# A change to a kernel

A Trainium2 kernel in Tile for eight cores. Each change is traced through the code before it is run; then its result is given, and at the end why.

## The inputs

From the reference program:

~~~python
D_MODEL = 1024
BATCH = 1
SEQ = 1024
DEPTH = 1
D_PLE = 256
CONV_WIDTH = 4
NORM_EPS = 1e-6
RG_WIDTH = D_MODEL // 2
RG_BLOCKS = 8
RG_BLOCK = RG_WIDTH // RG_BLOCKS
RG_C = 8.0
GDN_HEADS = 8
GDN_DK = 128
GDN_DV = 128
GDN_KEY = GDN_HEADS * GDN_DK
GDN_VAL = GDN_HEADS * GDN_DV
GDN_CHUNK = 64
S5_WIDTH = D_MODEL // 2
S5_GROUP = 16
S5_GROUPS = S5_WIDTH // S5_GROUP
S5_STATE = 64
D_MIX = RG_WIDTH + GDN_VAL + S5_WIDTH
N_IN = 2 * RG_WIDTH + 2 * GDN_KEY + 2 * GDN_VAL + 2 * GDN_HEADS + 2 * S5_WIDTH
kernel_name = 'hymba_style_rglru_gdn_s5_hybrid'
_first_inputs = setup_float32
_narrow_inputs = setup_float32
~~~

The reference program's inputs, by name, type and shape, before any split over the cores:

~~~text
x: bfloat16 [1, 1024, 1024]
p: bfloat16 [1, 1, 1024, 256]
norm_g: bfloat16 [1, 1024]
w_in: bfloat16 [1, 1024, 6160]
rg_conv_w: bfloat16 [1, 4, 512]
rg_conv_b: bfloat16 [1, 512]
rg_w_a: bfloat16 [1, 8, 64, 64]
rg_b_a: bfloat16 [1, 512]
rg_w_x: bfloat16 [1, 8, 64, 64]
rg_b_x: bfloat16 [1, 512]
rg_lambda: bfloat16 [1, 512]
gdn_conv_w: bfloat16 [1, 4, 3072]
gdn_a_log: bfloat16 [1, 8]
gdn_dt_bias: bfloat16 [1, 8]
gdn_norm_g: bfloat16 [1, 128]
s5_a_re: bfloat16 [1, 32, 64]
s5_a_im: bfloat16 [1, 32, 64]
s5_b_re: bfloat16 [1, 32, 64, 16]
s5_b_im: bfloat16 [1, 32, 64, 16]
s5_c_re: bfloat16 [1, 32, 16, 64]
s5_c_im: bfloat16 [1, 32, 16, 64]
s5_d: bfloat16 [1, 512]
s5_log_dt: bfloat16 [1, 32]
s5_w_glu: bfloat16 [1, 512, 512]
s5_b_glu: bfloat16 [1, 512]
w_out: bfloat16 [1, 2048, 1024]
ple_norm_g: bfloat16 [1, 1024]
ple_w_gate: bfloat16 [1, 1024, 1024]
ple_w_proj: bfloat16 [1, 256, 1024]
final_norm_g: bfloat16 [1024]
~~~

## The kernel

This version passes the check below. Parts that the changes do not touch are left out, as marked.

~~~python
import numpy as np
import concourse.bass as bass
from concourse import mybir
from concourse.libnrt import PhysicalAddress, get_dma_mask_from_physical, physical_to_logical_core_id
from concourse.kernels.custom_comms.mesh import tile_mesh_allgather_device, tile_mesh_alltoall_device
F32 = mybir.dt.float32
BF = mybir.dt.bfloat16
FH = mybir.dt.float16
ACT = mybir.ActivationFunctionType
OP = mybir.AluOpType
ALL = [list(range(8))]
CORES = ("core_a", "core_b", "hbm")
EPS = 1e-6
TWO_PI = 6.283185
def input_shard_spec():
    c = CORES
    return {
        "p": (None, None, c, None),
        "rg_conv_w": (None, None, c),
        "rg_conv_b": (None, c),
        "rg_w_a": (None, c, None, None),
        "rg_b_a": (None, c),
# ... lines 23 to 36 left out
def _consts():
    P = np.arange(128)
# ... lines 39 to 59 left out
    E = np.zeros((128, 4, 240))
# ... lines 61 to 64 left out
    F = np.zeros((128, 8, 112))
# ... lines 66 to 75 left out
def _phys_table(node):
    return {physical_to_logical_core_id(k, node): k for k in range(128)}
def kernel(tc, ins, outs):
    nc = tc.nc
    V, S, G, T = nc.vector, nc.scalar, nc.gpsimd, nc.tensor
# ... lines 81 to 84 left out
    with (
        tc.tile_pool(name="cst", bufs=1) as cst,
        tc.tile_pool(name="wk", bufs=2) as wk,
        tc.psum_pool(name="ps", bufs=4) as pp,
    ):
        _n = [0]
        def sb(shape, dt, name, tag=None):
            return cst.tile(shape, dt, name=name, tag=tag or name)
        def wt(shape, dt, tag, bufs=2):
            _n[0] += 1
            return wk.tile(shape, dt, name=f"{tag}_{_n[0]}", tag=tag, bufs=bufs)
        def ps(shape, tag="pa"):
            _n[0] += 1
            return pp.tile(shape, F32, name=f"ps_{_n[0]}", tag=tag, bufs={"pa": 2, "pi": 2, "pb": 2, "pc": 2}[tag])
        def after(later, earlier):
            tc.add_manual_dep(
                later.ins, earlier.ins.name,
                mybir.DependencyInfo(mybir.DependencyClass.NoSync, mybir.DependencyReason.DATA),
            )
        with tc.block(schedule_with_timeline_sim=True):
            cc = sb([128, carr.shape[1]], FH, "cc")
            def C(name, a=0, b=None):
                o, w = coff[name]
                return cc[:, o + a : o + (w if b is None else b)]
            def bc(ap, shape):
                return ap.to_broadcast(shape)
# ... lines 111 to 130 left out
            w_glu = sb([128, 8, 512], BF, "w_glu")
            w_pj = sb([128, 2, 1024], BF, "w_pj")
            p_sb = sb([128, 256], BF, "p_sb")
            w_in = ins["w_in"][0].rearrange("(k p) n -> p k n", p=128)
            wo = ins["w_out"][0]
            gcw = ins["gdn_conv_w"][0]
            def w_load(eng, tile, dst, src, w):
                eng.dma_start(
                    out=tile[:, :, dst : dst + w], in_=w_in[:, :, bass.ds(pid * w + src, w)],
                    allow_slow_non_contiguous=True,
                )
            SY, AC, PL = nc.sync, nc.scalar, nc.gpsimd
# ... lines 143 to 169 left out
            SY.dma_start(out=cc[:, c0:], in_=cdram[:, c0:])
            for r in (slice(0, 64), slice(64, 128)):
                SY.dma_start(out=wax[r, 0:64], in_=ins["rg_w_a"][0, 0])
                SY.dma_start(out=wax[r, 64:128], in_=ins["rg_w_x"][0, 0])
# ... lines 174 to 179 left out
            V.memset(eulr[:], float(np.e))
            def rsqrt(out_ap, in_ap, mul, eps, tag):
                w = in_ap.shape[1]
                t_ = wt([128, w], F32, tag)
                G.tensor_scalar(out=t_[:], in0=in_ap, scalar1=float(mul), scalar2=float(eps), op0=OP.mult, op1=OP.add)
                G.tensor_tensor(out=out_ap, in0=t_[:], in1=expm[:, 0:w], op=OP.pow)
            ssx = sb([128, 2], F32, "ssx")
            junk = sb([128, 1024], BF, "junk", "kt")
            V.scalar_tensor_tensor(out=junk[:], in0=x_own[:], scalar=1.0, in1=x_own[:], op0=OP.mult, op1=OP.mult, accum_out=ssx[:, 0:1])
            epst = sb([128, 1], F32, "epst")
            V.memset(epst[:], EPS)
            S.activation(out=ssx[:, 1:2], in_=ssx[:, 0:1], func=ACT.Sqrt, scale=1.0 / 1024, bias=epst[:])
            V.reciprocal(out=ssx[:, 1:2], in_=ssx[:, 1:2])
            dgx = sb([128, 128], BF, "dgx")
            V.tensor_scalar(out=dgx[:], in0=ident, scalar1=ssx[:, 1:2], scalar2=None, op0=OP.mult)
            pcA = sb([128, 16], F32, "pcA")
            pt = ps([128, 16])
            T.matmul(pt[:], pA[:], C("ident", 0, 16)[0:16, :], start=True, stop=True)
            V.tensor_copy(pcA[:], pt[:])
            hno = [sb([128, 4, 128], BF, f"hno{i}") for i in range(2)]
            hn = [sb([128, 8, 4, 128], BF, f"hn{i}") for i in range(2)]
            for hh in range(2):
# ... lines 202 to 209 left out
                )
            def gate(dst, src):
                V.tensor_copy(dst, src)
            gate(w_sb[0:1, 0, 0:512:64], hno[1][0:1, 0, 0:8])
            for dst, src, w in ((256, 512, 64), (320, 5648, 64), (128, 3072, 128), (0, 1024, 128), (384, 4096, 128)):
                w_load(SY, w_sb, dst, src, w)
            gate(p_sb[0:1, 0:1], hno[1][0:1, 0, 0:1])
            gate(w_pj[0:1, 0, 0:1], hno[1][0:1, 0, 0:1])
            gate(w_glu[64:65, 0, 0:1], hno[1][64:65, 0, 0:1])
            gate(w_rs[0:1, 0, 0:1], hno[1][0:1, 0, 0:1])
            gate(w_rs[64:65, 0, 0:1], hno[1][64:65, 0, 0:1])
            gate(fgb[0:1, 0:1], hno[1][0:1, 0, 0:1])
            SY.dma_start(out=p_sb[:], in_=ins["p"][0, 0])
            SY.dma_start(out=w_pj[:], in_=ins["ple_w_proj"][0].rearrange("(k p) n -> p k n", p=128))
            SY.dma_start(out=w_glu[64:128], in_=ins["s5_w_glu"][0].rearrange("(k p) n -> p k n", p=64))
            SY.dma_start(out=w_rs[0:64], in_=wo[0:512].rearrange("(k p) n -> p k n", p=64))
# ... lines 226 to 228 left out
            pt = ps([128, 13])
            T.matmul(pt[:], pG[:], C("ident", 0, 13)[0:13, :], start=True, stop=True)
            V.tensor_copy(pcG[:], pt[:])
            pcS = sb([128, 16], F32, "pcS")
            pt = ps([128, 16], "pc")
            T.matmul(pt[:], pS[:], C("ident", 0, 16)[0:16, :], start=True, stop=True)
            V.tensor_copy(pcS[:], pt[:])
            pt = ps([128, 16], "pc")
            T.matmul(pt[64:128, :], pS[:, 0:64], C("ident", 0, 16)[0:16, :], start=True, stop=True)
            V.tensor_copy(pcS[64:128, 4:12], pt[64:128, 4:12])
            lg = sb([128, 2], F32, "lg")
            pt = ps([128, 2], "pc")
            for pr in range(2):
                T.matmul(pt[:, pr : pr + 1], C("sel", pr * 128, pr * 128 + 128)[0:4, :], ldt[:], start=True, stop=True)
# ... lines 243 to 252 left out
            trn = sb([128, 2], F32, "trn")
            V.scalar_tensor_tensor(out=trn[:], in0=aim, scalar=float(1 / (2 * np.pi)), in1=dt_[:], op0=OP.mult, op1=OP.mult)
            MAG = 12582912.0
            def frac(dst, src, shape, tag, bufs=2):
                r = wt(shape, F32, tag, bufs)
                V.tensor_scalar(out=r[:], in0=src, scalar1=MAG, scalar2=None, op0=OP.add)
                V.tensor_scalar(out=r[:], in0=r[:], scalar1=MAG, scalar2=None, op0=OP.subtract)
                V.tensor_tensor(out=dst, in0=src, in1=r[:], op=OP.subtract)
            frac(trn[:], trn[:], [128, 2], "fr2")
            phi = sb([128, 2], F32, "phi")
# ... lines 263 to 270 left out
            sct = sb([128, 2, 2, 137], F32, "sct")
            sinT, cosT = sct[:, 0, :, 0:128], sct[:, 1, :, 0:128]
            magj = sb([128, 2, 9], F32, "magj")
            for pr in range(2):
                S.activation(out=magj[:, pr, :], in_=C("jtab"), func=ACT.Exp, scale=red[:, pr : pr + 1])
            S.activation(out=sct[:], in_=ang[:], func=ACT.Sin, scale=TWO_PI)
            cT = sb([128, 2, 2, 16], F32, "cT")
            pt = ps([128, 4, 16], "pc")
            for i in range(2):
                for pr in range(2):
                    T.matmul(pt[:, i * 2 + pr, :], cs[:, i, 2 * pr : 2 * pr + 2, :], C("ident", 0, 16)[0:16, :], start=True, stop=True)
            V.tensor_copy(cT[:].rearrange("p a b c -> p (a b) c"), pt[:])
            dconv = sb([128, 12, 128], BF, "dconv")
            for i in (4, 5, 6, 7, 0, 1, 2, 3, 8, 9, 10, 11):
                V.tensor_scalar(out=dconv[:, i, :], in0=ident, scalar1=pcG[:, i : i + 1], scalar2=0.5 if i // 4 == 1 else 1.0, op0=OP.mult, op1=OP.mult)
            pw = ps([128, 512], "pb")
            for _ in range(4):
                T.matmul(pw[:], wmx[:, 0:128], wmx[:], start=True, stop=True)
            for _ in range(11):
                T.matmul(pw[:], hno[1][:, 0, :], hno[1][:].rearrange("p a b -> p (a b)"), start=True, stop=True)
            qkvT = sb([128, 3, 1027], BF, "qkvT")
            uT = sb([128, 1027], BF, "uT")
            V.memset(qkvT[:, :, 0:3], 0.0)
            V.memset(uT[:, 0:3], 0.0)
            sg2 = sb([128, 1024], BF, "sg2")
            gz = sb([128, 8, 128], BF, "gz")
            ab = sb([128, 8, 2], F32, "ab")
            def proj(w, c, hf, tag):
                pt = ps([128, 512], tag)
                for k in range(8):
                    T.matmul(pt[:], w[:, k, c : c + 128], hn[k // 4][:, hf * 4 : hf * 4 + 4, k % 4, :], start=(k == 0), stop=(k == 7))
                return pt
            def proj_z(t):
                pt = ps([128, 4, 128], "pb")
                for tt in range(4):
                    for k in range(8):
                        T.matmul(pt[:, tt, :], hn[k // 4][:, t + tt, k % 4, :], w_sb[:, k, 384:512], start=(k == 0), stop=(k == 7))
                after(S.activation(out=gz[:, t : t + 4, :], in_=pt[:], func=ACT.Silu), last_sqrt)
            def proj_qkv(w, c, ct, hf, tag):
                pt = proj(w, c, hf, tag)
                dst = qkvT[:, ct, 3 + hf * 512 : 515 + hf * 512]
                with tc.high_priority():
                    if hf == 0:
                        V.tensor_copy(dst, pt[:])
                    else:
                        S.copy(dst, pt[:])
            kps = [ps([128, 512]) for _ in range(2)]
            abp = [ps([128, 8, 2], "pi") for _ in range(2)]
            for hf in range(2):
                for k in range(4):
                    T.matmul(kps[hf][:], w_k[:, k, 0:128], hn[0][:, hf * 4 : hf * 4 + 4, k, :], start=(k == 0), stop=False)
            def ab_half(i):
                for t in range(8):
                    for k in range(4):
                        T.matmul(abp[i][:, t, :], hn[i][:, t, k, :], w_k[:, i * 4 + k, 128:130], start=(k == 0), stop=(k == 3))
            ab_half(0)
            V.tensor_copy(ab[:], abp[0][:])
            pw = ps([128, 512], "pb")
            for _ in range(6):
                T.matmul(pw[:], hn[0][:, 0, 0, :], hn[0][:, 0:4, 0, :], start=True, stop=True)
            ab_half(1)
            V.tensor_tensor(out=ab[:], in0=ab[:], in1=abp[1][:], op=OP.add)
            for hf in range(2):
                for k in range(4, 8):
                    T.matmul(kps[hf][:], w_k[:, k, 0:128], hn[1][:, hf * 4 : hf * 4 + 4, k - 4, :], start=False, stop=(k == 7))
                V.tensor_copy(qkvT[:, 1, 3 + hf * 512 : 515 + hf * 512], kps[hf][:])
            kcv = [ps([128, 512]) for _ in range(2)]
            for hf in range(2):
                for j in range(4):
                    T.matmul(kcv[hf][:], dconv[:, 4 + j, :], qkvT[:, 1, hf * 512 + j : hf * 512 + j + 512], start=(j == 0), stop=(j == 3))
            sc = sb([128, 8, 8], F32, "sc")
            av, bv = ab[:, :, 1], ab[:, :, 0]
            spx = sb([128, 3, 9], F32, "spx")
            V.tensor_scalar(out=spx[:, 0, 0:8], in0=av, scalar1=gdf[:, 1:2], scalar2=None, op0=OP.add)
            V.tensor_scalar(out=spx[:, 0, 8:9], in0=pcS[:, 11:12], scalar1=-1.0, scalar2=None, op0=OP.mult)
            V.scalar_tensor_tensor(out=spx[:, 1], in0=spx[:, 0], scalar=-1.0, in1=spx[:, 0], op0=OP.mult, op1=OP.min)
            S.activation(out=spx[:, 1], in_=spx[:, 1], func=ACT.Exp)
            V.tensor_scalar(out=sc[:, 0], in0=bv, scalar1=-80.0, scalar2=-1.0, op0=OP.max, op1=OP.mult)
            S.activation(out=sc[:, 0], in_=sc[:, 0], func=ACT.Exp)
            S.activation(out=spx[:, 1], in_=spx[:, 1], func=ACT.Ln, bias=1.0)
            V.tensor_scalar(out=sc[:, 1], in0=sc[:, 0], scalar1=1.0, scalar2=None, op0=OP.add)
            V.reciprocal(out=sc[:, 1], in_=sc[:, 1])
            bet = sc[:, 1]
            V.scalar_tensor_tensor(out=spx[:, 2], in0=spx[:, 0], scalar=0.0, in1=spx[:, 1], op0=OP.max, op1=OP.add)
            gb = sb([128, 8], BF, "gb")
            V.tensor_scalar(out=gb[:], in0=spx[:, 2, 0:8], scalar1=nea[:], scalar2=-1.0, op0=OP.mult, op1=OP.mult)
            pt = ps([128, 3, 8], "pc")
            for i, nm in enumerate(("ucum", "lgt", "ones")):
                T.matmul(pt[:, i, :], C(nm), gb[:], start=True, stop=True)
            egs = sb([128, 3, 8], F32, "egs")
            S.activation(out=egs[:], in_=pt[:], func=ACT.Exp)
# ... lines 362 to 367 left out
            DT = sb([128, 8, 128], F32, "DT")
            EGR = sb([128, 1024], FH, "EGR", "kt")
            for hf in range(2):
                pt = ps([128, 4, 128], "pc")
                T.matmul(pt[:], C("lgt"), rmat[:, hf * 4 : hf * 4 + 4, :], start=True, stop=False)
                T.matmul(pt[:], ident, bc(C("neg")[:, None, :], [128, 4, 128]), start=False, stop=True)
                S.activation(out=DT[:, hf * 4 : hf * 4 + 4, :], in_=pt[:], func=ACT.Exp)
            for hf in range(2):
                pt = ps([128, 512], "pc")
                T.matmul(pt[:], C("ones"), rmat[:, hf * 4 : hf * 4 + 4, :], start=True, stop=True)
                last_exp = S.activation(out=EGR[:, hf * 512 : hf * 512 + 512], in_=pt[:], func=ACT.Exp)
# ... lines 379 to 387 left out
            TT = sb([128, 8, 64], FH, "TT")
            TM = sb([128, 8, 64], FH, "TM")
            XP = sb([128, 8, 64], FH, "XP")
            XQ = sb([128, 8, 64], FH, "XQ")
            TF = sb([128, 8, 128], FH, "TF")
# ... lines 393 to 396 left out
            i2b = bc(C("i2")[:, None, :], [128, 4, 64])
            halves = (slice(0, 64), slice(64, 128))
            lo, hi = halves
            levs = C("lev").rearrange("p (l c) -> p l c", l=6)
            def convT(part, hf, tag):
                pt = ps([128, 512], tag)
                for j in range(4):
                    T.matmul(pt[:], dconv[:, part * 4 + j, :], qkvT[:, part, hf * 512 + j : hf * 512 + j + 512], start=(j == 0), stop=(j == 3))
                return pt
            def sumsq(i, hf, tag):
                sq = wt([128, 512], BF, "thg")
                S.activation(out=sq[:], in_=tT[:, i, hf * 512 : hf * 512 + 512], func=ACT.Square)
                pt = ps([128, 4], tag)
                for tt in range(4):
                    T.matmul(pt[:, tt : tt + 1], sq[:, tt * 128 : tt * 128 + 128], C("ones", 0, 1), start=True, stop=True)
                V.tensor_scalar(out=ssq[:, i, hf * 4 : hf * 4 + 4], in0=pt[:], scalar1=EPS, scalar2=None, op0=OP.add)
            for hf in range(2):
                hs = slice(hf * 4, hf * 4 + 4)
                pt = kcv[hf]
                th = wt([128, 512], BF, "thc")
                S.activation(out=th[:], in_=pt[:], func=ACT.Tanh)
                V.scalar_tensor_tensor(out=tT[:, 0, hf * 512 : hf * 512 + 512], in0=th[:], scalar=1.0, in1=pt[:], op0=OP.add, op1=OP.mult)
                sumsq(0, hf, "pi")
                V.reciprocal(out=r5[:, 2, hs], in_=ssq[:, 0, hs])
                V.tensor_tensor(out=r5[:, 2, hs], in0=r5[:, 2, hs], in1=bet[:, hs], op=OP.mult)
            for hf in range(2):
                hs = slice(hf * 4, hf * 4 + 4)
                for t in range(hf * 4, hf * 4 + 4):
                    V.tensor_scalar(out=DT[:, t, :], in0=DT[:, t, :], scalar1=r5[:, 2, t : t + 1], scalar2=None, op0=OP.mult)
                pt = ps([128, 4, 128])
                for tt in range(4):
                    t = hf * 4 + tt
                    sl = slice(t * 128, t * 128 + 128)
                    T.matmul(pt[:, tt, :], tT[:, 0, sl], tT[:, 0, sl], start=True, stop=True)
                for r in halves:
# ... lines 432 to 439 left out
            for hf in range(2):
                hs = slice(hf * 4, hf * 4 + 4)
                tl = range(hf * 4, hf * 4 + 4)
                pt = ps([128, 4, 64], "pi")
                for t in tl:
                    for r in halves:
                        T.matmul(pt[r, t % 4, :], TT[r, t, :], C("i2")[r, :], start=True, stop=True)
                S.copy(TM[:, hs], pt[:])
                G.tensor_tensor(out=r5[:, 3, hs], in0=ssq[:, 0, hs], in1=exph[:, 0:4], op=OP.pow)
                G.tensor_tensor(out=r5[:, 4, hs], in0=r5[:, 2, hs], in1=edl[:, hs], op=OP.mult)
            for l in range(1, 6):
                for hf in range(2):
                    hs = slice(hf * 4, hf * 4 + 4)
                    tl = range(hf * 4, hf * 4 + 4)
                    zz = ps([128, 2, 4, 64], "pi")
                    pt = zz[:, 0]
                    for t in tl:
# ... lines 457 to 464 left out
                    for t in tl:
                        for r in halves:
                            T.matmul(p1[r, t % 4, :], TT[r, t, :], XP[r, t, :], start=True, stop=True)
                    S.copy(TM[:, hs], p1[:])
                    if l < 5:
                        (V.tensor_copy if hf == 0 else S.copy)(TT[:, hs], p2[:])
                    else:
                        V.tensor_copy(TF[lo, hs, lo], p2[lo])
                        S.copy(TF[hi, hs, hi], p2[hi])
            for hf in range(2):
                hs = slice(hf * 4, hf * 4 + 4)
                tl = range(hf * 4, hf * 4 + 4)
                zz = ps([128, 2, 4, 64], "pi")
                pt = zz[:, 0]
                for t in tl:
# ... lines 480 to 486 left out
            for j in range(4):
                G.tensor_scalar(out=dcr[:, j, :], in0=C("ident", 0, 64)[0:64, :], scalar1=pcS[0:64, 4 + j : 5 + j], scalar2=None, op0=OP.mult)
            for hf in range(2):
                pt = proj(w_u, 0, hf, "pb")
                (V.tensor_copy if hf == 0 else S.copy)(uT[:, 3 + hf * 512 : 515 + hf * 512], pt[:])
            rgp = sb([128, 8], F32, "rgp")
            V.tensor_scalar(out=rgp[:, 4:5], in0=spx[:, 2, 8:9], scalar1=-4.0, scalar2=None, op0=OP.mult)
            V.tensor_scalar(out=rgp[:, 5:6], in0=spx[:, 2, 8:9], scalar1=4.0, scalar2=None, op0=OP.mult)
            V.tensor_scalar(out=rgp[:, 6:8], in0=pcS[:, 9:11], scalar1=0.5, scalar2=None, op0=OP.mult)
            xr = sb([128, 512], BF, "xr")
            pt = ps([128, 512], "pc")
            for hf in range(2):
                for j in range(4):
# ... lines 500 to 507 left out
            for i in range(2):
                pt = ps([128, 512], "pc")
                for r in halves:
                    T.matmul(pt[r, :], wax[r, i * 64 : i * 64 + 64], xr[r, :], start=True, stop=True)
                S.activation(out=tr[i], in_=pt[:], func=ACT.Tanh, scale=0.5, bias=rgp[:, 6 + i : 7 + i])
            S.activation(out=aa, in_=tr[0], func=ACT.Exp, scale=rgp[:, 4:5], bias=rgp[:, 4:5])
            S.activation(out=tr[0], in_=tr[0], func=ACT.Tanh, scale=rgp[:, 5:6], bias=rgp[:, 5:6])
            S.activation(out=m2, in_=aa, func=ACT.Square)
            V.scalar_tensor_tensor(out=m2, in0=m2, scalar=1.0, in1=tr[0], op0=OP.add, op1=OP.mult)
            last_sqrt = S.activation(out=m2, in_=m2, func=ACT.Sqrt, scale=0.25)
# ... lines 518 to 522 left out
            V.tensor_tensor_scan(out=hr[:, 512:1024], data0=aa[64:128], data1=m2[64:128], initial=carry[64:128, :], op0=OP.mult, op1=OP.add)
            def scale(eng, dst, part, t, col):
                if eng is S:
                    return S.activation(out=dst, in_=sil[:, part, t, :], func=ACT.Copy, scale=col[:, t : t + 1])
                eng.tensor_scalar(out=dst, in0=sil[:, part, t, :], scalar1=col[:, t : t + 1], scalar2=None, op0=OP.mult)
            for hf in range(2):
                hs = slice(hf * 4, hf * 4 + 4)
                pt = ps([128, 4, 128], "pb")
# ... lines 531 to 572 left out
            for pr in range(2):
# ... lines 574 to 582 left out
                for hg in range(2):
                    r = slice(hg * 64, hg * 64 + 64)
                    G.tensor_tensor(out=clr[r, 2 * pr + hg], in0=a1[r], in1=a2[r], op=OP.subtract)
                a1 = wt(sh, F32, "s5a")
# ... lines 587 to 590 left out
                for hg in range(2):
                    r = slice(hg * 64, hg * 64 + 64)
                    G.tensor_scalar(out=ncli[r, 2 * pr + hg], in0=a1[r], scalar1=-1.0, scalar2=None, op0=OP.mult)
                sh = [128, 8, 16]
# ... lines 595 to 605 left out
            BT = sb([128, 4, 128], BF, "BT")
            pt = ps([128, 4, 128], "pc")
            for ri in range(2):
                for pr in range(2):
                    T.matmul(pt[:, ri * 2 + pr, :], bbs[:, ri, pr], ident, start=True, stop=True)
            S.copy(BT[:], pt[:])
            krow = sb([16, 4, 128], BF, "krow")
            pt = ps([16, 4, 128], "pc")
            for g in range(4):
                pr, r0 = g // 2, (g % 2) * 64
                T.matmul(pt[:, g, :], bbh[:, 0, pr, :], clr[:, g, 0:8, :], start=True, stop=False)
                T.matmul(pt[:, g, :], bbh[:, 1, pr, :], ncli[:, g, 0:8, :], start=False, stop=True)
            S.copy(krow[:], pt[:])
            for g in range(4):
                dgd = wt([16, 16], BF, "dgd")
                G.tensor_scalar(out=dgd[:], in0=C("ident", 0, 16)[0:16, :], scalar1=pcS[0:16, 12 + g : 13 + g], scalar2=None, op0=OP.mult)
                G.tensor_tensor(out=krow[:, g, 0:16], in0=krow[:, g, 0:16], in1=dgd[:], op=OP.add)
            toep = sb([128, 4, 128], BF, "toep")
            G.memset(toep[:], 0.0)
            for s in range(8):
                nc.sync.dma_start(out=toep[16 * (7 - s) : 16 * (7 - s) + 16, :, 16 * s : 128], in_=krow[:, :, 0 : 128 - 16 * s])
            sRS = sb([128, 8, 256], BF, "sRS")
            G.memset(sRS[0:64, :, 128:256], 0.0)
            U = sb([128, 4, 128], BF, "U")
            uv = uT[64:128, 3:1027].rearrange("p (c s) -> p s c", s=8)
            pt = ps([128, 4, 128], "pc")
            for g in range(4):
                for s in range(8):
                    o = g * 240 + 112 - 16 * (7 - s)
                    T.matmul(pt[:, g, :], C("esel", o, o + 128)[64:128, :], uv[:, s, :], start=(s == 0), stop=(s == 7))
            S.copy(U[:], pt[:])
            vp = ps([128, 2, 2, 128], "pc")
            for ri in range(2):
                for g in range(4):
                    pr, hg = g // 2, g % 2
                    T.matmul(vp[hg * 64 : hg * 64 + 64, ri, pr, :], BT[:, ri * 2 + pr, hg * 64 : hg * 64 + 64], U[:, g, :], start=True, stop=True)
            vs = rgB[:, 0:512].rearrange("p (a b c) -> p a b c", a=2, b=2)
            S.copy(vs[:], vp[:])
            ww = rgB[:, 512:1024].rearrange("p (a b c) -> p a b c", a=2, b=2)
            t5 = sb([128, 2, 128], F32, "t5")
# ... lines 646 to 665 left out
            V.tensor_tensor(out=xs[:, 1, :, 1:129], in0=t8[:], in1=t6[:], op=OP.add)
            yp = ps([128, 4, 128], "pc")
            for g in range(4):
                pr, r0 = g // 2, (g % 2) * 64
# ... lines 670 to 673 left out
            z5 = sb([128, 4, 128], BF, "z5")
            S.activation(out=y3[:], in_=yp[:], func=ACT.Square, scale=float(np.sqrt(0.044715)))
            V.scalar_tensor_tensor(out=y3[:], in0=y3[:], scalar=1.0, in1=yp[:], op0=OP.add, op1=OP.mult)
            S.activation(out=y3[:], in_=y3[:], func=ACT.Tanh, scale=float(np.sqrt(2 / np.pi)))
            V.scalar_tensor_tensor(out=z5[:], in0=y3[:], scalar=1.0, in1=yp[:], op0=OP.add, op1=OP.mult)
            for hh in range(2):
                pt = ps([128, 4, 128], "pc")
                for tq in range(4):
                    t = hh * 4 + tq
                    for g in range(4):
                        o = t * 112 + 48 - 16 * g
                        T.matmul(pt[64:128, tq, :], C("fsel", o, o + 64), z5[:, g, :], start=(g == 0), stop=(g == 3))
                dst = sRS[64:128, :, 0:128].rearrange("p s (c t) -> p t s c", t=8)[:, hh * 4 : hh * 4 + 4]
                S.copy(dst, pt[64:128].rearrange("p t (s c) -> p t s c", s=8))
            for hf in range(2):
                proj_qkv(w_sb, 128, 2, hf, "pa")
            for hf in range(2):
                proj_qkv(w_sb, 0, 0, hf, "pb")
            for hf in range(2):
                pt = ps([128, 4, 128], "pa")
                for tt in range(4):
                    t = hf * 4 + tt
# ... lines 696 to 698 left out
            for hf in range(2):
                pt = convT(0, hf, "pa")
                after(S.activation(out=tT[:, 1, hf * 512 : hf * 512 + 512], in_=pt[:], func=ACT.Silu), last_sqrt)
            epq = sb([128, 8], F32, "epq")
            for hf in range(2):
                hs = slice(hf * 4, hf * 4 + 4)
                for t in range(hf * 4, hf * 4 + 4):
                    scale(V, wuin[:, t, 128:256], 2, t, r5[:, 3])
                pt = ps([128, 4, 128], "pa")
                for tt in range(4):
                    t = hf * 4 + tt
                    sl = slice(t * 128, t * 128 + 128)
                    T.matmul(pt[:, tt, :], tT[:, 0, sl], tT[:, 1, sl], start=True, stop=True)
                V.tensor_tensor(out=AqT[:, hs], in0=pt[:], in1=DT[:, hs], op=OP.mult)
                V.tensor_tensor(out=qe[:, hf * 512 : hf * 512 + 512], in0=tT[:, 1, hf * 512 : hf * 512 + 512], in1=EGR[:, hf * 512 : hf * 512 + 512], op=OP.mult)
            for hf in range(2):
                pt = proj(w_sb, 256, hf, "pb")
                after(S.activation(out=sg2[:, hf * 512 : hf * 512 + 512], in_=pt[:], func=ACT.Silu), last_sqrt)
            for t in (0, 4):
                proj_z(t)
            with tc.high_priority():
                nW = sb([128, 8, 128], FH, "nW")
                Ub = sb([128, 8, 128], BF, "Ub")
                PT = sb([128, 8, 128], FH, "PT")
                QT = sb([128, 8, 128], FH, "QT")
                w_g0 = sb([128, 5, 1024], BF, "w_g0", "nt")
                w_g1 = sb([128, 3, 1024], BF, "w_g1", "sil")
                SY.dma_start(out=w_g0[:], in_=wo[512:1152].rearrange("(k p) n -> p k n", p=128))
                SY.dma_start(out=w_g1[:], in_=wo[1152:1536].rearrange("(k p) n -> p k n", p=128))
                sG = sb([128, 8, 128], BF, "sG")
                sso = sb([128, 8], F32, "sso")
                ro = sb([128, 8], F32, "ro")
                sts = [None]
                def wu(t):
                    pt = ps([128, 2, 256])
                    for tt in range(2):
                        T.matmul(pt[:, tt, :], TF[:, t + tt, :], wuin[:, t + tt, :], start=True, stop=True)
                    S.mul(nW[:, t : t + 2, :], pt[:, :, 0:128], -1.0)
                    V.tensor_copy(Ub[:, t : t + 2, :], pt[:, :, 128:256])
                def ptile(t):
                    pt = ps([128, 128], "pi")
                    T.matmul(pt[:], nW[:, t, :], kdec[:, t, :], start=True, stop=True)
                    V.scalar_tensor_tensor(out=PT[:, t, :], in0=ident, scalar=egl[:, t : t + 1], in1=pt[:], op0=OP.mult, op1=OP.add)
                def step(t):
                    sps = ps([128, 128], "pi")
                    T.matmul(sps[:], kdec[:, t, :], Ub[:, t, :], start=True, stop=(t == 0))
                    if t:
                        T.matmul(sps[:], PT[:, t, :], sts[t][:], start=False, stop=True)
                    sn = wt([128, 128], BF, "st", 8)
                    V.tensor_copy(sn[:], sps[:])
                    sts.append(sn)
                def qtile(hf):
                    pt = ps([128, 4, 128])
                    T.matmul(pt[:], ident, qe[:, hf * 512 : hf * 512 + 512], start=True, stop=False)
                    for tt in range(4):
                        t = hf * 4 + tt
                        T.matmul(pt[:, tt, :], nW[:, t, :], AqT[:, t, :], start=False, stop=(tt == 3))
                    S.copy(QT[:, hf * 4 : hf * 4 + 4, :], pt[:])
                for t in range(0, 8, 2):
                    wu(t)
                    for tt in (t, t + 1):
                        if tt < 7:
                            if tt:
                                ptile(tt)
                            step(tt)
                    if t % 4 == 2:
                        qtile(t // 4)
            G.tensor_tensor(out=sRS[0:64, :, 0:128], in0=hr.rearrange("p (s t) -> p s t", s=8), in1=sg2[0:64].rearrange("p (s t) -> p s t", s=8), op=OP.mult)
            V.scalar_tensor_tensor(out=sRS[64:128, :, 128:256], in0=sRS[64:128, :, 0:128], scalar=0.5, in1=sg2[64:128].rearrange("p (s t) -> p s t", s=8), op0=OP.mult, op1=OP.mult)
            rRS = sb([128, 8, 256], BF, "rRS", "qkvT")
            tile_mesh_alltoall_device(tc, rRS[:], sRS[:], replica_groups=ALL, stream="rs")
            for hf in range(2):
                hs = slice(hf * 4, hf * 4 + 4)
                sumsq(1, hf, "pb")
                V.tensor_scalar(out=epq[:, hs], in0=ssq[:, 1, hs], scalar1=128.0 * EPS, scalar2=None, op0=OP.mult)
            pT = sb([128, 2, 128], BF, "pT")
            pt = ps([128, 2, 128], "pb")
            for k in range(2):
                T.matmul(pt[:, k, :], p_sb[:, k * 128 : k * 128 + 128], ident, start=True, stop=True)
            S.copy(pT[:], pt[:])
            pj = sb([128, 1024], BF, "pj")
            for hh in range(2):
                pt = ps([128, 512], "pb")
                for k in range(2):
                    T.matmul(pt[:], pT[:, k, :], w_pj[:, k, hh * 512 : hh * 512 + 512], start=(k == 0), stop=(k == 1))
                S.mul(pj[:, hh * 512 : hh * 512 + 512], pt[:], 0.5)
            w_gt0 = sb([128, 4, 1024], BF, "w_gt0", "hn0")
            w_gt1 = sb([128, 4, 1024], BF, "w_gt1", "hn1")
            SY.dma_start(out=w_gt0[:], in_=ins["ple_w_gate"][0, 0:512].rearrange("(k p) n -> p k n", p=128))
            SY.dma_start(out=w_gt1[:], in_=ins["ple_w_gate"][0, 512:1024].rearrange("(k p) n -> p k n", p=128))
            for hf in range(2):
                hs = slice(hf * 4, hf * 4 + 4)
                op_ = ps([128, 4, 128])
                for tt in range(4):
                    t = hf * 4 + tt
                    T.matmul(op_[:, tt, :], AqT[:, t, :], Ub[:, t, :], start=True, stop=(t == 0))
                    if t:
                        T.matmul(op_[:, tt, :], QT[:, t, :], sts[t][:], start=False, stop=True)
                for tt in range(4):
                    t = hf * 4 + tt
                    j1 = wt([128, 128], BF, "jo")
                    S.activation(out=j1[:], in_=op_[:, tt, :], func=ACT.Square, accum_out=sso[:, t : t + 1])
                yo = wt([128, 4, 128], BF, "yo", 2)
                V.tensor_tensor(out=yo[:], in0=op_[:], in1=gz[:, hs, :], op=OP.mult)
                V.scalar_tensor_tensor(out=ro[:, hs], in0=sso[:, hs], scalar=1.0 / 128, in1=epq[:, hs], op0=OP.mult, op1=OP.add)
                G.tensor_tensor(out=ro[:, hs], in0=ro[:, hs], in1=expm[:, 0:4], op=OP.pow)
                pt = ps([128, 4, 128])
                for tt in range(4):
                    t = hf * 4 + tt
                    dgo = wt([128, 128], BF, "dgo", 4)
                    V.tensor_scalar(out=dgo[:], in0=ident, scalar1=ro[:, t : t + 1], scalar2=None, op0=OP.mult)
                    T.matmul(pt[:, tt, :], yo[:, tt, :], dgo[:], start=True, stop=True)
                S.activation(out=sG[:, hs, :], in_=pt[:], func=ACT.Copy, scale=pcG[:, 12:13])
            rG = sb([128, 8, 128], BF, "rG")
            tile_mesh_alltoall_device(tc, rG[:], sG[:], replica_groups=ALL, stream="g")
            pt = ps([128, 512], "pc")
            T.matmul(pt[:], ones1, bgl[:], start=True, stop=False)
            for k in range(8):
                T.matmul(pt[:], rRS[64:128, k, 0:128], w_glu[64:128, k, :], start=False, stop=(k == 7))
            thl = wt([128, 512], BF, "thg")
            S.activation(out=thl[:], in_=pt[:], func=ACT.Tanh, scale=0.5)
            for hh in range(2):
                pt = ps([128, 4, 128], "pc")
                for b in range(4):
                    rb = hh * 4 + b
                    T.matmul(pt[64:128, b, :], thl[:, rb * 64 : rb * 64 + 64], ident, start=True, stop=True)
                V.scalar_tensor_tensor(out=rRS[64:128, hh * 4 : hh * 4 + 4, 0:128], in0=pt[64:128], scalar=1.0, in1=rRS[64:128, hh * 4 : hh * 4 + 4, 128:256], op0=OP.add, op1=OP.mult)
            h1 = sb([128, 1024], F32, "h1", "wuin")[:]
            tlt = sb([128, 3, 1024], F32, "tlt", "rg3")
            h2, th2 = tlt[:, 0, :], tlt[:, 1, :]
            hb = sb([128, 1024], BF, "hb", "qe")
            st2 = sb([128, 8], F32, "st2")
            hps = [ps([128, 512], "pb") for _ in range(2)]
            for hh in range(2):
                for k in range(8):
                    T.matmul(hps[hh][:], rRS[:, k, 0:128], w_rs[:, k, hh * 512 : hh * 512 + 512], start=(k == 0), stop=False)
            pw = ps([128, 512], "pc")
            for _ in range(8):
                T.matmul(pw[:, 0:256], sG[:, 4, :], sG[:, 4:6, :], start=True, stop=True)
            for hh in range(2):
                for k in range(8):
                    wg = w_g0[:, k] if k < 5 else w_g1[:, k - 5]
                    T.matmul(hps[hh][:], rG[:, k, :], wg[:, hh * 512 : hh * 512 + 512], start=False, stop=(k == 7))
            hT = sb([128, 8, 128], BF, "hT", "DT")
            for hh in range(2):
                sl = slice(hh * 512, hh * 512 + 512)
                V.tensor_tensor(out=h1[:, sl], in0=hps[hh][:], in1=x_own[:, sl], op=OP.add)
                S.copy(hb[:, sl], h1[:, sl])
                pt = ps([128, 4, 128], "pc")
                for k in range(4):
                    kk = hh * 4 + k
                    T.matmul(pt[:, k, :], hb[:, kk * 128 : kk * 128 + 128], ident, start=True, stop=True)
                if hh == 0:
                    V.tensor_tensor(out=hT[:, 0:4], in0=pt[:], in1=bc(pcA[:, 8:12][:, :, None], [128, 4, 128]), op=OP.mult)
                else:
                    V.tensor_tensor(out=hT[:, 4:8], in0=pt[:], in1=bc(pcA[:, 12:16][:, :, None], [128, 4, 128]), op=OP.mult)
            for hh in range(2):
                sl = slice(hh * 512, hh * 512 + 512)
                jk = wt([128, 512], BF, "thg")
                S.activation(out=jk[:], in_=h1[:, sl], func=ACT.Square, accum_out=st2[:, hh : hh + 1])
            V.tensor_tensor(out=st2[:, 2:3], in0=st2[:, 0:1], in1=st2[:, 1:2], op=OP.add)
            rsqrt(st2[:, 3:4], st2[:, 2:3], 4.0 / 1024, 4 * EPS, "rsh")
            gps = [ps([128, 512]) for _ in range(2)]
            for hh in range(2):
                for k in range(8):
                    T.matmul(gps[hh][:], hT[:, k, :], (w_gt0, w_gt1)[k // 4][:, k % 4, hh * 512 : hh * 512 + 512], start=(k == 0), stop=(k == 7))
            for hh in range(2):
                sl = slice(hh * 512, hh * 512 + 512)
                th = th2[:, sl]
                S.activation(out=th, in_=gps[hh][:], func=ACT.Tanh, scale=st2[:, 3:4])
                V.scalar_tensor_tensor(out=th, in0=th, scalar=1.0, in1=pj[:, sl], op0=OP.add, op1=OP.mult)
                V.tensor_tensor(out=h2[:, sl], in0=th, in1=h1[:, sl], op=OP.add)
                jk = wt([128, 512], BF, "thg")
                S.activation(out=jk[:], in_=h2[:, sl], func=ACT.Square, accum_out=st2[:, 4 + hh : 5 + hh])
            V.tensor_tensor(out=st2[:, 6:7], in0=st2[:, 4:5], in1=st2[:, 5:6], op=OP.add)
            rsqrt(st2[:, 7:8], st2[:, 6:7], 1.0 / 1024, EPS, "rsh")
            for hh in range(2):
                sl = slice(hh * 512, hh * 512 + 512)
                V.tensor_tensor(out=h2[:, sl], in0=h2[:, sl], in1=fgb[:, sl], op=OP.mult)
            ob = sb([128, 1024], BF, "ob", "kt")
            V.tensor_scalar(out=ob[:, 0:512], in0=h2[:, 0:512], scalar1=st2[:, 7:8], scalar2=None, op0=OP.mult)
            S.activation(out=ob[:, 512:1024], in_=h2[:, 512:1024], func=ACT.Copy, scale=st2[:, 7:8])
        every = sb([128, 8, 1024], BF, "every", "w_rs")
        NP = 4
        cw = 1024 // NP
        with tc.collective(replica_groups=ALL, shared_outs=[every[:]], sems=NP, stream="o") as c2:
            for arm in tc.SwitchCoreId([mybir.EngineType.Pool, mybir.EngineType.SP]):
# ... lines 886 to 888 left out
                if rank:
                    root = PhysicalAddress.from_phys(peers[0], node_id=arm.node_id_4)
                    for c in range(NP):
                        sl = slice(c * cw, c * cw + cw)
                        c2.remote_dma(
                            every[:, rank, sl], ob[:, sl], remote_sem=c2.sems[c], pid=root.pnc, routing_id=root.rid,
                            dma_engine_mask=get_dma_mask_from_physical(arm.pa.phys, peers[0]),
                        )
                else:
                    nc.sync.dma_start(out=out[0][0:128, :], in_=ob[:])
                    c2.wait_entry_barrier(synchronizes=[every[:]])
                    got = sum(bin(get_dma_mask_from_physical(q, arm.pa.phys)).count("1") for q in peers[1:])
                    for c in range(NP):
                        sl = slice(c * cw, c * cw + cw)
                        c2.wait_inc(c2.sems[c], got, acquire=[every[:, :, sl]])
                        nc.sync.dma_start(
                            out=out[0][128:1024, sl].rearrange("(r p) f -> p r f", p=128), in_=every[:, 1:8, sl])
~~~

## The check

Each version is built for the chip and then run in the instruction-level simulator with its race detector on. The run must end, and the outputs must be finite and agree with the reference within bounds. A version can fail by a data race, a semaphore race, a deadlock, NaN or inf, wrong values, a read of memory that it has not written, or a refusal by the build. The simulator fills memory that was never written with NaN and refuses most reads of bytes that still belong to an earlier tile. Tile gives a tile its slot at its first write; tiles of one tag take their slots in the order in which the code first writes them, while other ready work may be reordered; a deadlock over slots is found when the kernel is built.

## Change 1, to the kernel above

~~~diff
--- before.py
+++ after.py
@@ -313,7 +313,7 @@
                     if hf == 0:
                         V.tensor_copy(dst, pt[:])
                     else:
-                        S.copy(dst, pt[:])
+                        G.tensor_copy(dst, pt[:])
             kps = [ps([128, 512]) for _ in range(2)]
             abp = [ps([128, 8, 2], "pi") for _ in range(2)]
             for hf in range(2):
@@ -763,32 +763,24 @@
                             step(tt)
                     if t % 4 == 2:
                         qtile(t // 4)
-            G.tensor_tensor(out=sRS[0:64, :, 0:128], in0=hr.rearrange("p (s t) -> p s t", s=8), in1=sg2[0:64].rearrange("p (s t) -> p s t", s=8), op=OP.mult)
-            V.scalar_tensor_tensor(out=sRS[64:128, :, 128:256], in0=sRS[64:128, :, 0:128], scalar=0.5, in1=sg2[64:128].rearrange("p (s t) -> p s t", s=8), op0=OP.mult, op1=OP.mult)
+            for hf in range(2):
+                hs = slice(hf * 4, hf * 4 + 4)
+                cs_ = slice(hf * 512, hf * 512 + 512)
+                G.tensor_tensor(out=sRS[0:64, hs, 0:128], in0=hr[:, cs_].rearrange("p (s t) -> p s t", s=4), in1=sg2[0:64, cs_].rearrange("p (s t) -> p s t", s=4), op=OP.mult)
+                V.scalar_tensor_tensor(out=sRS[64:128, hs, 128:256], in0=sRS[64:128, hs, 0:128], scalar=0.5, in1=sg2[64:128, cs_].rearrange("p (s t) -> p s t", s=4), op0=OP.mult, op1=OP.mult)
             rRS = sb([128, 8, 256], BF, "rRS", "qkvT")
             tile_mesh_alltoall_device(tc, rRS[:], sRS[:], replica_groups=ALL, stream="rs")
             for hf in range(2):
                 hs = slice(hf * 4, hf * 4 + 4)
                 sumsq(1, hf, "pb")
                 V.tensor_scalar(out=epq[:, hs], in0=ssq[:, 1, hs], scalar1=128.0 * EPS, scalar2=None, op0=OP.mult)
-            pT = sb([128, 2, 128], BF, "pT")
-            pt = ps([128, 2, 128], "pb")
-            for k in range(2):
-                T.matmul(pt[:, k, :], p_sb[:, k * 128 : k * 128 + 128], ident, start=True, stop=True)
-            S.copy(pT[:], pt[:])
-            pj = sb([128, 1024], BF, "pj")
-            for hh in range(2):
-                pt = ps([128, 512], "pb")
-                for k in range(2):
-                    T.matmul(pt[:], pT[:, k, :], w_pj[:, k, hh * 512 : hh * 512 + 512], start=(k == 0), stop=(k == 1))
-                S.mul(pj[:, hh * 512 : hh * 512 + 512], pt[:], 0.5)
             w_gt0 = sb([128, 4, 1024], BF, "w_gt0", "hn0")
             w_gt1 = sb([128, 4, 1024], BF, "w_gt1", "hn1")
             SY.dma_start(out=w_gt0[:], in_=ins["ple_w_gate"][0, 0:512].rearrange("(k p) n -> p k n", p=128))
             SY.dma_start(out=w_gt1[:], in_=ins["ple_w_gate"][0, 512:1024].rearrange("(k p) n -> p k n", p=128))
             for hf in range(2):
                 hs = slice(hf * 4, hf * 4 + 4)
-                op_ = ps([128, 4, 128])
+                op_ = ps([128, 4, 128], ("pa", "pi")[hf])
                 for tt in range(4):
                     t = hf * 4 + tt
                     T.matmul(op_[:, tt, :], AqT[:, t, :], Ub[:, t, :], start=True, stop=(t == 0))
@@ -797,7 +789,10 @@
                 for tt in range(4):
                     t = hf * 4 + tt
                     j1 = wt([128, 128], BF, "jo")
-                    S.activation(out=j1[:], in_=op_[:, tt, :], func=ACT.Square, accum_out=sso[:, t : t + 1])
+                    if hf == 0 or tt == 3:
+                        S.activation(out=j1[:], in_=op_[:, tt, :], func=ACT.Square, accum_out=sso[:, t : t + 1])
+                    else:
+                        V.scalar_tensor_tensor(out=j1[:], in0=op_[:, tt, :], scalar=1.0, in1=op_[:, tt, :], op0=OP.mult, op1=OP.mult, accum_out=sso[:, t : t + 1])
                 yo = wt([128, 4, 128], BF, "yo", 2)
                 V.tensor_tensor(out=yo[:], in0=op_[:], in1=gz[:, hs, :], op=OP.mult)
                 V.scalar_tensor_tensor(out=ro[:, hs], in0=sso[:, hs], scalar=1.0 / 128, in1=epq[:, hs], op0=OP.mult, op1=OP.add)
@@ -832,9 +827,17 @@
             for hh in range(2):
                 for k in range(8):
                     T.matmul(hps[hh][:], rRS[:, k, 0:128], w_rs[:, k, hh * 512 : hh * 512 + 512], start=(k == 0), stop=False)
-            pw = ps([128, 512], "pc")
-            for _ in range(8):
-                T.matmul(pw[:, 0:256], sG[:, 4, :], sG[:, 4:6, :], start=True, stop=True)
+            pT = sb([128, 2, 128], BF, "pT")
+            pt = ps([128, 2, 128], "pc")
+            for k in range(2):
+                T.matmul(pt[:, k, :], p_sb[:, k * 128 : k * 128 + 128], ident, start=True, stop=True)
+            S.copy(pT[:], pt[:])
+            pj = sb([128, 1024], BF, "pj")
+            for hh in range(2):
+                pt = ps([128, 512], "pc")
+                for k in range(2):
+                    T.matmul(pt[:], pT[:, k, :], w_pj[:, k, hh * 512 : hh * 512 + 512], start=(k == 0), stop=(k == 1))
+                S.mul(pj[:, hh * 512 : hh * 512 + 512], pt[:], 0.5)
             for hh in range(2):
                 for k in range(8):
                     wg = w_g0[:, k] if k < 5 else w_g1[:, k - 5]
~~~

### Trace

1. The diff, hunk by hunk.
 - `proj_qkv`: for `hf == 1` the copy from `pt` (PSUM, tag given by the caller) to `qkvT` moves from `S.copy` to `G.tensor_copy`.
 - The gating into `sRS`: one G and one V instruction become two each, over `hs` and `cs_`.
 - The `pT`/`pj` block leaves its place before `w_gt0`; it used PSUM tag "pb".
 - `op_` takes tag "pa" for `hf` 0 and "pi" for `hf` 1.
 - The sum of squares for `hf` 1, `tt` 0 to 2, moves from S to `V.scalar_tensor_tensor` with `accum_out`.
 - The eight `pw` matmuls on `sG` go; the `pT`/`pj` block comes there with PSUM tag "pc".

2. The copy in `proj_qkv`. `proj` does `pt = ps([128, 512], tag)`, and `ps` calls `pp.tile(shape, F32, ...)` with `pp` from `tc.psum_pool(name="ps", bufs=4)`. So `pt` is 128 partitions by 512 fp32, one 2 KiB PSUM bank. Is the new operand legal for its engine? `G = nc.gpsimd`, so `G.tensor_copy(dst, pt[:])` reads PSUM on GpSimd. The Trainium skill's PSUM page says that GpSimd can never touch PSUM, with no read and no write port, and that an operand there fails the back end's verifier with "GPSIMD Instructions cannot access PSUM".

3. Is the branch reached? The callers are `for hf in range(2): proj_qkv(w_sb, 128, 2, hf, "pa")` and `for hf in range(2): proj_qkv(w_sb, 0, 0, hf, "pb")`. Trip `hf = 0` takes `V.tensor_copy`, legal. Trip `hf = 1` takes the else branch, with `dst = qkvT[:, ct, 515:1027]`. It is emitted twice, for `ct = 2` and `ct = 0`. Nothing reroutes it: the engine is named outright, so no automatic choice of engine applies. The instruction is on every core and every schedule, and it is refused before any run.

4. Do other G instructions in the printed code read PSUM, which would contradict this? `G.tensor_tensor(out=r5[:, 3, hs], in0=ssq..., in1=exph...)` reads SBUF tiles; `G.tensor_scalar(out=dcr...)` reads `C("ident")` and `pcS`, both SBUF; `G.tensor_tensor(out=krow...)` reads `krow` and `dgd`, SBUF; `rsqrt` is called on `st2`, SBUF. The printed G work stays off PSUM, so `pt` is a new kind of operand for this engine.

5. The split gating. For `hf = 0`, `hs = 0:4`, `cs_ = 0:512`; `hr[:, 0:512]` viewed with `s=4` gives t = 128, shape [64, 4, 128], matching `sRS[0:64, 0:4, 0:128]`. For `hf = 1`, `hs = 4:8`, `cs_ = 512:1024`, same shape. The old view with `s=8` also had t = 128, so element (s, t) maps to column 128s + t as before. `hr` is indexed two-dimensionally in `hr[:, 512:1024]`, so the slice is valid. The V instruction has both tensor inputs starting at partition 64, one quadrant. Both halves are complete in code order before `tile_mesh_alltoall_device` reads `sRS[:]`. The name `hs` is set again before later use; `cs_` does not overwrite `cs`. This closes.

6. The tag of `op_`. Tags "pa", "pi", "pb", "pc" have two buffers each, eight banks in all, and [128, 4, 128] fp32 is 2 KiB, one bank; "pi" already holds `zz` of [128, 2, 4, 64], the same 2 KiB. The nearest earlier "pi" users are `ptile` and `step`, each evacuated by V to `PT` or `sn`. With `hf = 1` the `op_` tile is read by S, V and `yo`, then free. No later printed "pi" tile waits on it. No cycle of slots appears.

7. The new V sum of squares: both inputs are `op_[:, tt, :]`, in PSUM. Is that legal? The same PSUM page states that a VectorE instruction may take at most one tensor input from PSUM; given two, trn2 reads the second as zeros and reports no error. Here `in0` and `in1` are both PSUM tensors, and `scalar=1.0` is an immediate. The earlier `junk` line with the same form reads `x_own`, which the SBUF-style use as a DMA-loaded residual suggests but whose allocation is left out. By the skill the accumulated sums for t = 4, 5, 6 would be zero on the chip, leaving `ro` too large. Whether the simulator models the zeros is not stated. It is a second fault, later in the code.

8. The `pT`/`pj` move. `p_sb` and `w_pj` are loaded much earlier and have tags of their own, so they survive. `pj` is first read at `in1=pj[:, sl]`, after the gate matmuls, still after its writes. `pT` and `pj` keep their own slots and the total does not change.

 The "pc" tag: at the new place, preceding "pc" tiles are the two `pt[64:128]` tiles of the GLU, evacuated by V. Then come `pt` [128, 2, 128], two [128, 512] tiles, each read by S right away, then the `hh` loop's "pc" tiles. With two slots each frees in order. `hps` holds both "pb" slots over this stretch; using "pc" avoids a wait on them. `hps` has open accumulation groups in its own banks, so the `start=True` of the "pc" matmuls clears bits only in other banks.

9. The removed `pw` matmuls wrote a tile that nothing read. `sG` loses a reader only. This closes.

10. Weighing. The certain and earliest fault is step 2: a GpSimd read of a PSUM tile, emitted twice on every schedule, which the rules of the hardware forbid and which the build checks. The two-PSUM-input V instruction of step 7 is also against the rules, as wrong values on silicon or as a refusal, and it stands later in the code. Both point away from a pass, and the forecast is that the build refuses the kernel at `G.tensor_copy(dst, pt[:])`.

Verdict before the run: the build refuses it (chance of passing: 2 in 100).

### Result

The version was refused by the build.

~~~text
ValueError: I-1232 (InstTensorCopy): ins[0], tensor 'ps_82_1223', is in PSUM, which the Pool engine (nc.gpsimd) cannot read or write, and the compiler refuses it. Issue this instruction on nc.vector or nc.scalar, or give it a tensor in SBUF
~~~

## Trying a fix

Step 2 found this fault: ins[0], 'ps_82_1223', is the `pt` that `G.tensor_copy(dst, pt[:])` reads. The copy needs an engine with a PSUM port; VectorE keeps it off ScalarE. Step 7's two PSUM inputs need an SBUF copy in `j1` first.

~~~diff
--- before.py
+++ after.py
@@ -314,5 +314,5 @@
                         V.tensor_copy(dst, pt[:])
                     else:
-                        G.tensor_copy(dst, pt[:])
+                        V.tensor_copy(dst, pt[:])
             kps = [ps([128, 512]) for _ in range(2)]
             abp = [ps([128, 8, 2], "pi") for _ in range(2)]
@@ -793,5 +793,6 @@
                         S.activation(out=j1[:], in_=op_[:, tt, :], func=ACT.Square, accum_out=sso[:, t : t + 1])
                     else:
-                        V.scalar_tensor_tensor(out=j1[:], in0=op_[:, tt, :], scalar=1.0, in1=op_[:, tt, :], op0=OP.mult, op1=OP.mult, accum_out=sso[:, t : t + 1])
+                        V.tensor_copy(j1[:], op_[:, tt, :])
+                        V.scalar_tensor_tensor(out=j1[:], in0=j1[:], scalar=1.0, in1=j1[:], op0=OP.mult, op1=OP.mult, accum_out=sso[:, t : t + 1])
                 yo = wt([128, 4, 128], BF, "yo", 2)
                 V.tensor_tensor(out=yo[:], in0=op_[:], in1=gz[:, hs, :], op=OP.mult)
~~~

VectorE may read PSUM, and the squares now take both inputs from `j1` in SBUF, so both refusable forms are gone. No tile or tag is added. The new risks are bf16 rounding of the three squared blocks, small beside the bf16 `yo`, and a slot or schedule fault hidden behind the refusal; steps 5, 6 and 8 show none. A pass is likely. Chance of passing: 88 in 100.

The patched version passed the check.

The pass confirms that the patch cures the fault for the check; the patched version was not run on a chip. It gives up the copy's move to GpSimd, and `j1` now rounds three blocks to bf16 before squaring. `S.copy` in `proj_qkv` would also have been legal. The second hunk was not tested alone, and no run shows a refusal of the second form.

## Why change 1 failed

The deciding rule is that Pool can neither read nor write PSUM; it stands in the message and in the Trainium skill's PSUM page. Before the change `S.copy(dst, pt[:])` kept this copy on ScalarE, which may read PSUM. The second rule, one PSUM tensor input for a VectorE instruction, comes from the same page; there `S.activation`, with its single input `op_[:, tt, :]`, kept to it.

On a chip. The build refuses this version, so no program exists and nothing reaches a chip.

The trace in hindsight. The forecast was right. Step 2 decided it, and step 3 showed that the branch is emitted twice. Step 7's second fault is absent from the patched version, where `V.tensor_copy` fills `j1` and the squares read `j1` twice. No result shows how the builder or simulator treats the two PSUM inputs: the build stopped at the other instruction first. Step 7's remark on `x_own` rested on left-out lines and was marked so. Steps 5, 6, 8 and 9 closed the gating split, the `op_` tags, the `pT`/`pj` move and the dropped `pw` matmuls; the patched version keeps all four and passed the check.

To carry over. When a copy is moved to `nc.gpsimd`, trace its source and destination back to their pools: a tile from `psum_pool` is refused there. For a sum of squares moved to VectorE, count the tensor inputs that lie in PSUM; the skill allows one.
